# A change to a kernel

A Trainium2 kernel in raw Bass. Each change is traced through the code before it is run; then its result is given, and at the end why.

## The inputs

From the reference program:

~~~python
D_MODEL = 1024
BATCH = 1
SEQ = 1024
DEPTH = 2
DEC_BATCH = 8
DEC_SEQ = 8
PAST_LEN = 512
PAGE_SIZE = 128
N_META = 16
BLOCK = 128
N_EVEN = (DEPTH + 1) // 2
N_ODD = DEPTH // 2
H_A = 8
DH_A = 64
W_A = H_A * DH_A
SB_BIAS_LO = 5.0
SB_BIAS_HI = 9.0
H_B = 8
DH_B = 64
W_B = H_B * DH_B
R_DECAY = 64
R_ICLR = 64
R_GATE = 128
B_COLS = 3 * W_B + R_DECAY + R_ICLR + R_GATE
AB_COLS = 3 * W_A + B_COLS
H_C = 4
DK_C = 128
DV_C = 256
QK_C = H_C * DK_C
V_C = H_C * DV_C
CONV_W = 4
C_COLS = 2 * QK_C + V_C + 2 * H_C + V_C
D_FF = math.ceil(8 * D_MODEL / 3 / 256) * 256
RMS_EPS = 1e-6
GN_EPS = 64e-5
kernel_name = 'sb_rwkv7_mlstm_hybrid_step'
~~~

The reference program's inputs, by name, type and shape:

~~~text
x_prompt: float32 [1, 1024, 1024]
x_sample: float32 [8, 8, 1024]
cache_k: float32 [1, 40, 128, 8, 64]
cache_v: float32 [1, 40, 128, 8, 64]
page_table: int32 [8, 4]
state_wkv: float32 [1, 8, 8, 64, 64]
state_shift: float32 [1, 8, 1792]
state_mlstm_c: float32 [1, 8, 4, 128, 256]
state_mlstm_n: float32 [1, 8, 4, 128]
state_mlstm_m: float32 [1, 8, 4]
state_conv: float32 [1, 8, 3, 1024]
meta_tokens: float32 [16, 1024]
g_mix_pre: float32 [2, 1024]
g_mix_post: float32 [2, 1024]
g_ffn_pre: float32 [2, 1024]
g_ffn_post: float32 [2, 1024]
w_in_ab: float32 [1, 1024, 3328]
w_out_ab: float32 [1, 1024, 1024]
sb_bias: float32 [1, 8]
rwkv_mu: float32 [1, 1792]
rwkv_w0: float32 [1, 512]
rwkv_w_decay_up: float32 [1, 64, 512]
rwkv_a0: float32 [1, 512]
rwkv_w_iclr_up: float32 [1, 64, 512]
rwkv_w_gate_up: float32 [1, 128, 512]
rwkv_k_k: float32 [1, 512]
rwkv_k_a: float32 [1, 512]
rwkv_r_k: float32 [1, 512]
rwkv_ln_w: float32 [1, 512]
rwkv_ln_b: float32 [1, 512]
w_in_c: float32 [1, 1024, 3080]
conv_w: float32 [1, 4, 1024]
conv_b: float32 [1, 1024]
mlstm_b_i: float32 [1, 4]
mlstm_b_f: float32 [1, 4]
mlstm_norm_w: float32 [1, 1024]
w_out_c: float32 [1, 1024, 1024]
w_ffn_gate: float32 [2, 1024, 2816]
w_ffn_up: float32 [2, 1024, 2816]
w_ffn_down: float32 [2, 2816, 1024]
~~~

## The kernel

This version passes the check below. Parts that the changes do not touch are left out, as marked.

~~~python
from contextlib import ExitStack
from itertools import accumulate
from math import exp
import concourse.bass as bass
from concourse import mybir
ALU = mybir.AluOpType
ACT = mybir.ActivationFunctionType
F32 = mybir.dt.float32
F32R = mybir.dt.float32r
I32 = mybir.dt.int32
ds = bass.ds
P = 128
D_MODEL = 1024
KT = D_MODEL // P
N_META, SEQ = 16, 1024
TP = N_META + SEQ
NSEQ, LSEQ = 8, 8
TS = NSEQ * LSEQ
T = TP + TS
NCH = 3
CW = T // NCH
NH, DH = 8, 64
NPAIR = NH // 2
B_TILES = 14
# ... lines 25 to 28 left out
RMS_EPS, GN_EPS = 1e-6, 64e-5
# ... lines 30 to 32 left out
TILES = [(0, N_META)] + [(N_META + P * j, P) for j in range(SEQ // P)] + [(TP, TS)]
def chunk(c):
    return slice(c * CW, (c + 1) * CW)
class Stage:
    def __init__(self, nc, name):
        self.nc, self.name, self.ctx, self.semaphores = nc, name, ExitStack(), []
# ... lines 39 to 50 left out
        for sem in self.semaphores:
            self.nc.release_semaphore(sem)
        return done
    def sb(self, name, shape, dt=F32):
        return self.ctx.enter_context(self.nc.sbuf_tensor(f"{self.name}_{name}", shape, dt))
    def sem(self, name):
        self.semaphores.append(self.nc.alloc_semaphore(name=f"{self.name}_{name}"))
        return self.semaphores[-1]
    def sems(self, name, n):
        return [self.sem(f"{name}{k}") for k in range(n)]
    def pool_dma_sem(self, name):
        return self.nc.alloc_semaphore(name=f"{self.name}_{name}")
    def block(self):
        return self.ctx.enter_context(self.nc.Block())
EXP_LN_SET = 6
def load_exp_ln(nc, act):
    act.add_instruction(mybir.InstLoadActFuncSet(act_func_set_id=EXP_LN_SET, name=nc.get_next_instruction_name(),
                                                 engine=mybir.EngineType.Activation))
class Steps:
    def __init__(self, *names):
        self.names = names
        self.at = {n: k for k, n in enumerate(names)}
        assert len(self.at) == len(names)
    def __call__(self, name, i=0):
        return i * len(self.names) + (self.at[name] + 2)
    def before(self, i):
# ... lines 77 to 83 stand in the diff
        ("earlier", 1.0, 0.0, ALU.is_gt, -1, 1),
# ... lines 85 to 93 stand in the diff
                pool.memset(c[name][:, :], value).then_inc(filled, 1)
            pool.memset(c["ones"][:, :], 1.0).then_inc(filled, 1)
            pool.memset(c["neg_ones"][:, :], -1.0).then_inc(filled, 1)
            pool.memset(c["pair_ones"][:, :], 0.0).then_inc(filled, 1)
            pool.wait_ge(filled, len(built) + 3)
# ... lines 99 to 106 left out
            pool.affine_select(out=same, in_=c["ones"][0:TS, 0:TS].rearrange("r (b t) -> r b t", t=LSEQ),
                               compare_op=ALU.is_ge, fill=0.0, base=0, pattern=[[-LSEQ, NSEQ], [0, LSEQ]],
                               channel_multiplier=1).then_inc(made, 1)
            pool.wait_ge(made, len(built) + 3)
            pool.affine_select(out=same, in_=same, compare_op=ALU.is_ge, fill=0.0, base=LSEQ - 1,
                               pattern=[[LSEQ, NSEQ], [0, LSEQ]], channel_multiplier=-1).then_inc(made, 1)
            pool.wait_ge(made, len(built) + 4)
            for m in ("earlier", "up_to", "later_row"):
# ... lines 115 to 237 stand in the diff
        self.eps, self.eps_set = s.sb("sum_eps", [P, 1]), s.sem("sum_eps_set")
        self.squared, self.added, self.summed = s.sem("y_squared"), s.sem("y_sq_added"), s.sem("y_summed")
        self.weighed, self.log_done, self.exp_done, self.rstd_done = (s.sem(n) for n in
                                                                      ("y_weighed", "y_log", "y_exp", "y_rstd"))
    def on_pool(self, pool):
        pool.memset(self.eps[:, :], RMS_EPS).then_inc(self.eps_set, 1)
    def on_tensor(self, pe):
        for ch in range(NCH):
            pe.wait_ge(self.added, (KT - 1) * NCH - (NCH - 1 - ch))
            pe.matmul(self.banks(ch), self.c["ones"][:, :], self.ysum[:, chunk(ch)], start=True, stop=True
                      ).then_inc(self.summed, 1)
    def on_act(self, act):
        act.wait_ge(self.eps_set, 1)
        for ch in range(NCH):
# ... lines 252 to 276 left out
class Added:
    def __init__(self, src, y, rstd, post, pre, hi, lo):
        self.src, self.y, self.rstd, self.post, self.pre, self.hi, self.lo = src, y, rstd, post, pre, hi, lo
    def enter(self, s, c, bank):
        self.c, self.bank = c, bank
        self.eps, self.eps_set = s.sb("x_eps", [P, 1]), s.sem("x_eps_set")
        self.scaled, self.added = s.sem("y_scaled"), s.sem("x_added")
        self.hi_done, self.lo_done, self.sq_done = s.sem("x_hi_done"), s.sem("x_lo_done"), s.sem("x_sq_done")
        self.summed, self.log_done, self.rstd_done = s.sem("x_summed"), s.sem("x_log"), s.sem("x_rstd")
        self.order = [(ch, k) for ch in range(NCH) for k in range(KT)]
    def on_pool(self, pool):
        pool.memset(self.eps[:, :], RMS_EPS).then_inc(self.eps_set, 1)
    def on_act(self, act, between):
# ... lines 290 to 292 left out
        def root(ch):
            at = self.rstd[:, chunk(ch)]
            act.wait_ge(self.summed, ch + 1)
            act.activation(at, self.bank, ACT.Ln, bias=self.eps[:, 0:1], scale=1.0 / D_MODEL).then_inc(self.log_done, 1)
            act.wait_ge(self.log_done, ch + 1)
            act.activation(at, at, ACT.Exp, scale=-0.5).then_inc(self.rstd_done, 1)
        LAG = 3
        act.wait_ge(self.eps_set, 1)
        for n, (ch, k) in enumerate(self.order):
# ... lines 302 to 344 left out
def three_passes(pe, out, w_hi, w_lo, x_hi, x_lo, first, last):
    pe.matmul(out, w_hi, x_hi, start=first, stop=False)
    pe.matmul(out, w_hi, x_lo, start=False, stop=False)
    return pe.matmul(out, w_lo, x_hi, start=False, stop=last)
def project_qkv(nc, name, c, x, w, store, edge, conv_w, conv_b, conv_state, conv_in):
# ... lines 350 to 352 left out
    W = PAD + TP + NSEQ * SEQ_W
# ... lines 354 to 356 left out
        w_raw = s.sb("w_raw", [P, 2, KT, P])
        w_hi, w_lo = s.sb("w_hi", [P, 2, KT, P], F32R), s.sb("w_lo", [P, 2, KT, P], F32R)
# ... lines 359 to 361 left out
        ps = s.ctx.enter_context(nc.psum_tensor(f"{name}_ps", [P, 2, 3, 512], F32))
        sum_ps = s.ctx.enter_context(nc.psum_tensor(f"{name}_sum_ps", [P, 512], F32))
        conv_ps = s.ctx.enter_context(nc.psum_tensor(f"{name}_conv_ps", [P, 512], F32))
        raw_in, hi_done, lo_done = s.sems("raw_in", 2), s.sems("hi_done", 2), s.sems("lo_done", 2)
        unit_done, copied = s.sems("unit_done", 2), s.sems("copied", 2)
# ... lines 367 to 371 left out
        hi, lo = x.hi, x.lo
        x.enter(s, c, sum_ps[:, 0:CW])
        w_tiles = w.rearrange("(k p) n -> p k n", p=P)
        samples_at = PAD + TP
        block = s.block()
# ... lines 377 to 380 left out
            def load(i, p):
                sp.dma_start(w_raw[:, p, :, :], w_tiles[:, :, ds(i * 256 + p * P, P)]).then_inc(raw_in[p], 16)
# ... lines 383 to 396 left out
            def split(i, p):
                act.wait_ge(raw_in[p], (i + 1) * 16)
                act.wait_ge(unit_done[p], i * 3 + 1)
                act.activation(w_hi[:, p, :, :], w_raw[:, p, :, :], ACT.Copy).then_inc(hi_done[p], 1)
# ... lines 401 to 438 left out
            def split(i, p):
                dve.wait_ge(hi_done[p], i + 1)
                dve.tensor_tensor(w_lo[:, p, :, :], w_raw[:, p, :, :], w_hi[:, p, :, :].bitcast(F32),
                                  ALU.subtract).then_inc(lo_done[p], 1)
# ... lines 443 to 539 left out
def project_heads(nc, name, c, hi, lo, w, mix, rstd, move=None):
    n = KT // 2
    with Stage(nc, name) as s:
        w_raw = s.sb("w_raw", [P, 2, KT, P])
        w_hi, w_lo = s.sb("w_hi", [P, 2, KT, P], F32R), s.sb("w_lo", [P, 2, KT, P], F32R)
        ysum, sq = s.sb("ysum", [P, T]), s.sb("sq", [P, 2, T])
        ps = s.ctx.enter_context(nc.psum_tensor(f"{name}_ps", [P, 2, 3, 512], F32))
        raw_in, hi_done, lo_done = s.sems("raw_in", 2), s.sems("hi_done", 2), s.sems("lo_done", 2)
        unit_done, copied = s.sems("unit_done", 2), s.sems("copied", 2)
        x_hi_done, x_lo_done, moved = s.sem("x_hi_done"), s.sem("x_lo_done"), s.sem("moved")
        sums = Sums(s, c, ysum, rstd, lambda ch: ps[:, 0, ch, 0:CW])
        w_tiles = w.rearrange("(k p) n -> p k n", p=P)
        units = [(u // 2, u % 2) for u in range(KT)]
        block = s.block()
# ... lines 554 to 564 left out
        def _(pool):
            sums.on_pool(pool)
        @block.scalar
        def _(act):
            def split(u):
                i, p = units[u]
                act.wait_ge(raw_in[p], (i + 1) * 16)
                if i:
                    act.wait_ge(unit_done[p], i * 3)
                act.activation(w_hi[:, p, :, :], w_raw[:, p, :, :], ACT.Copy).then_inc(hi_done[p], 1)
# ... lines 575 to 598 left out
            def split(u):
                i, p = units[u]
                dve.wait_ge(hi_done[p], i + 1)
                dve.tensor_tensor(w_lo[:, p, :, :], w_raw[:, p, :, :], w_hi[:, p, :, :].bitcast(F32),
                                  ALU.subtract).then_inc(lo_done[p], 1)
# ... lines 604 to 645 left out
def ffn(nc, name, c, x, w_gate, w_up, w_down, acc):
    with Stage(nc, name) as s:
        w_raw = s.sb("w_raw", [P, 2, KT, P])
        w_hi, w_lo = s.sb("w_hi", [P, 3, KT, P], F32R), s.sb("w_lo", [P, 3, KT, P], F32R)
        gate, h = s.sb("gate", [P, NCH, CW]), s.sb("h", [P, NCH, CW])
        h_hi, h_lo = s.sb("h_hi", [P, 2, T], F32R), s.sb("h_lo", [P, 2, T], F32R)
        ps = s.ctx.enter_context(nc.psum_tensor(f"{name}_ps", [P, 8, 512], F32))
        SLABS = 6
        raw_in, w_hi_done, w_lo_done = s.sems("raw_in", SLABS), s.sems("w_hi_done", SLABS), s.sems("w_lo_done", SLABS)
# ... lines 655 to 661 left out
        hi, lo = x.hi, x.lo
        x.enter(s, c, ps[:, 7, 0:CW])
        ysum = w_raw[:, :, :, :].rearrange("p x k n -> p (x k n)")[:, 0:T]
        sums = Sums(s, c, ysum, x.rstd, lambda ch: ps[:, ch, 0:CW], by=h)
        tiles = {0: w_gate.rearrange("(k p) n -> p k n", p=P), 1: w_up.rearrange("(k p) n -> p k n", p=P)}
        block = s.block()
# ... lines 668 to 676 left out
        def _(pool):
            x.on_pool(pool)
            sums.on_pool(pool)
        @block.scalar
        def _(act):
            def split(i, m):
                act.wait_ge(raw_in[m], (i + 1) * 16)
                done, per_pass, value = slot_free[m]
                act.wait_ge(done, i * per_pass + (value + 1))
                act.activation(w_hi[:, m % 3, :, :], w_raw[:, m % 2, :, :], ACT.Copy).then_inc(w_hi_done[m], 1)
# ... lines 687 to 730 left out
            def split(i, m):
                dve.wait_ge(w_hi_done[m], i + 1)
                dve.tensor_tensor(w_lo[:, m % 3, :, :], w_raw[:, m % 2, :, :], w_hi[:, m % 3, :, :].bitcast(F32),
                                  ALU.subtract).then_inc(w_lo_done[m], 1)
# ... lines 735 to 866 left out
def store_added(nc, c, xT, y, rstd, post, o):
    with Stage(nc, "store") as s:
        y_out = s.sb("y_out", [P, 2, D_MODEL])
        ps = s.ctx.enter_context(nc.psum_tensor("store_ps", [P, 8, 512], F32))
        scaled, added = s.sem("scaled"), s.sem("added")
        turned, copied, stored = s.sem("turned"), s.sem("copied"), s.sems("stored", 2)
        block = s.block()
        dst = [o["y_prompt"][0, P * j:P * j + P, :] for j in range(SEQ // P)] \
# ... lines 875 to 906 left out
        def _(act):
            for n, (_, rows) in enumerate(TILES[1:]):
                if n >= 2:
                    act.wait_ge(stored[n % 2], 16 * (n // 2))
                for half in range(2):
                    u = 2 * n + half
                    act.wait_ge(turned, u + 1)
                    act.activation(y_out[0:rows, n % 2, half * 512:half * 512 + 512], ps[0:rows, u % 8, :], ACT.Copy
                                   ).then_inc(copied, 1)
        @block.sync
        def _(sp):
            n_tiles = len(TILES) - 1
            for n, (_, rows) in enumerate(TILES[1:]):
                sp.wait_ge(copied, 2 * n + 2)
# ... lines 921 to 946 stand in the diff
        ps = s.ctx.enter_context(nc.psum_tensor(f"{name}_ps", [P, n, P], F32))
        turned, copied, stored = s.sem("turned"), s.sem("copied"), s.sem("stored")
        block = s.block()
        @block.tensor
        def _(pe):
            for k in range(n):
                pe.transpose(ps[0:rows, k, :], src[:, k, :], c["ident"][:, :]).then_inc(turned, 1)
        @block.vector
        def _(dve):
            dve.wait_ge(turned, n)
            dve.tensor_copy(out[:, :], ps[0:rows, :, :].rearrange("r k n -> r (k n)")).then_inc(copied, 1)
        @block.sync
        def _(sp):
            sp.wait_ge(copied, 1)
# ... lines 961 to 971 stand in the diff
    EXTRAS.append([(f"vT{ch}", f"bonus{ch}") for ch in range(NCH)])
    bank_of = {EXTRAS[j][ch][0]: (NCH * j + ch) % 2 for j in range(5) for ch in range(NCH)}
# ... lines 974 to 990 left out
    PE, ACTS, DVE = Steps(*extra_order), Steps(*act_n), Steps(*dve_n)
    evicted_by = {n: (DVE, f"norm_max{n[4]}") if n[:4] == "norm" else (DVE, n) if n[:5] == "bonus" else
# ... lines 993 to 999 stand in the diff
        k_tok, v_tok = s.sb("k_tok", [P, len(TILES), P]), s.sb("v_tok", [P, len(TILES), P])
        up_w, gate_w = s.sb("up_w", [P, P]), s.sb("gate_w", [P, P])
# ... lines 1002 to 1007 left out
        al_ro, be_ka, raw, norm = xT[:, 0:2, :], xT[:, 2:4, :], xT[:, 4:7, :], xT[:, 7, :]
        log_w, iclr, gate, cum = (mix[:, k, :] for k in range(4))
# ... lines 1010 to 1016 stand in the diff
        pe_done, act_done, dve_done = s.sem("pe_done"), s.sem("act_done"), s.sem("dve_done")
# ... lines 1018 to 1024 stand in the diff
        def vec(name):
# ... lines 1026 to 1042 stand in the diff
                    sp.dma_start(pars[:, k, :], vec(name)).then_inc(params_in, 16)
                for k in range(3):
                    sp.dma_start(pars[:, MU_R + k, :], vec("rwkv_mu")[:, 4 * k:4 * k + 4]).then_inc(params_in, 16)
# ... lines 1046 to 1049 left out
            for i in range(NPAIR):
                for j in range(1, 6):
                    load(nth(i, j), j % 2, slice((i + COLS[j]) * P, (i + COLS[j] + 1) * P))
                load(nth(i, 6), 0, slice((i + COLS[0] + 1) * P, (i + COLS[0] + 2) * P))
                if i + 1 < NPAIR:
                    sp.wait_ge(pe_done, PE("gate2", i))
# ... lines 1056 to 1062 stand in the diff
            pool.sem_inc(saved, 1)
            def store(dst, src, done=stored):
                pool.dma_start(dst, src).then_inc(done, 16)
# ... lines 1066 to 1091 left out
        def _(pe):
            def unit_chunk(u, slot, ch):
                for k in range(KT):
                    mm = three_passes(pe, ps[:, slot, ch, in_bank], w_hi[:, slot, k, :], w_lo[:, slot, k, :],
                                      hi[:, k, chunk(ch)], lo[:, k, chunk(ch)], k == 0, k == KT - 1)
                mm.then_inc(unit_done[slot], 1)
            def small_product(i, name, w, moving):
                ch, bank = int(name[-1]), bank_of[name]
                pe.matmul(extra[:, bank, in_bank], w, moving[:, chunk(ch)], start=True, stop=True).then_inc(pe_done, 1)
            def turn(name, src):
                q, bank = int(name[-1]), bank_of[name]
# ... lines 1103 to 1114 left out
            def extra_product(i, name):
# ... lines 1116 to 1136 left out
                elif what == "kT":
                    if ch == 0:
                        pe.wait_ge(copied[1], (nth(i, 3) + 1) * 3)
                    turn(name, out_sb[:, 1, :])
                else:
# ... lines 1142 to 1160 stand in the diff
                    pe.wait_ge(lo_done[slot], u + 1)
                    pe.wait_ge(copied[slot], u * 3)
# ... lines 1163 to 1167 left out
        def _(act):
            def step(ins):
                ins.then_inc(act_done, 1)
            def split(u, slot):
                act.wait_ge(raw_in[slot], (u + 1) * 16)
                act.wait_ge(unit_done[slot], u * 3)
                act.activation(w_hi[:, slot, :, :], w_raw[:, slot, :, :], ACT.Copy).then_inc(hi_done[slot], 1)
# ... lines 1175 to 1181 left out
            def first_split(slot):
                act.wait_ge(raw_in[slot], 16)
                act.activation(w_hi[:, slot, :, :], w_raw[:, slot, :, :], ACT.Copy).then_inc(hi_done[slot], 1)
# ... lines 1185 to 1187 left out
            def tokens(i, name, dst):
                q, bank = int(name[-1]), bank_of[name]
                act.wait_ge(pe_done, PE(name, i))
                if q < 2:
                    step(act.activation(dst[:, 4 * q:4 * q + 4, :], extra[:, bank, :].rearrange("r (k n) -> r k n", n=P),
                                        ACT.Copy))
                else:
# ... lines 1195 to 1204 stand in the diff
                if slot == 0:
                    split(1, 0)
                copy_edge(0, slot, slice(at, at + 1))
# ... lines 1208 to 1259 left out
        def _(dve):
            def step(ins):
                ins.then_inc(dve_done, 1)
            def split(u, slot):
                dve.wait_ge(hi_done[slot], u + 1)
                dve.tensor_tensor(w_lo[:, slot, :, :], w_raw[:, slot, :, :], w_hi[:, slot, :, :].bitcast(F32),
                                  ALU.subtract).then_inc(lo_done[slot], 1)
# ... lines 1267 to 1274 left out
                                         ).then_inc(done, 1)
            def mixed(i, k, u, slot, before):
                dve.wait_ge(copied[slot], (u + 1) * 3)
# ... lines 1278 to 1287 stand in the diff
            shifted(low_rank[:, :], out_sb[:, 0, :], mu2[:, 0:1], slice(12, 13), once_dve, 0)
            dve.wait_ge(copied[1], 3)
            dve.wait_ge(once_dve, 4)
            shifted(gate_in[:, :], out_sb[:, 1, :], mu2[:, 1:2], slice(13, 14), once_dve, 4)
            dve.tensor_scalar(pars[:, KEEP, :], pars[:, K_A, :], -1.0, 1.0, ALU.mult, ALU.add).then_inc(once_dve, 1)
# ... lines 1293 to 1361 left out
class FirstPair:
    def __init__(self, nc, ctx, prep):
        self.prep = prep
        self.al_ro, self.be_ka, self.v_feat = (
            ctx.enter_context(nc.sbuf_tensor(f"ahead_{name}", shape, F32))
            for name, shape in (("al_ro", [P, 2, 2, T]), ("be_ka", [P, 2, 2, T]), ("v_feat", [P, 2, T])))
        self.loaded = [nc.alloc_semaphore(name=f"ahead_loaded{slot}") for slot in range(2)]
    def of_pair(self, i, k, n):
        return self.prep[(i * 6 + k) * P:(i * 6 + k + n) * P, :].rearrange("(x p) t -> p x t", p=P)
    def load(self, sp, i):
        sp.dma_start(self.be_ka[:, i % 2, :, :], self.of_pair(i, 2, 2)).then_inc(self.loaded[i % 2], 16)
        sp.dma_start(self.al_ro[:, i % 2, :, :], self.of_pair(i, 0, 2)).then_inc(self.loaded[i % 2], 16)
        sp.dma_start(self.v_feat[:, i % 2:i % 2 + 1, :], self.of_pair(i, 4, 1)).then_inc(self.loaded[i % 2], 16)
def attention_sample(nc, c, proj, v_new, cache_k, cache_v, page_table, bias, mix, block_drams, ahead,
                     edge, shift_prompt, shift_sample):
    W = NSEQ * NH * LSEQ
    with Stage(nc, "atts") as s:
        q, k_new = s.sb("q", [P, NPAIR, TS]), s.sb("k_new", [P, NPAIR, TS])
        q_diag = s.sb("q_diag", [P, NPAIR, NSEQ, 2, LSEQ])
        WIN = 2 * NH * LSEQ
# ... lines 1382 to 1392 left out
        sum_ps = s.ctx.enter_context(nc.psum_tensor("atts_sum_ps", [P, W], F32))
# ... lines 1394 to 1400 left out
        turned, kT_done = s.sem("turned"), s.sem("kT_done")
        EDGES = (8, B_TILES - 8)
        shift_out = s.sb("shift_out", [NSEQ + 1, EDGES[0] * P])
        shift_ps = s.ctx.enter_context(nc.psum_tensor("atts_shift_ps", [P, EDGES[0], P], F32))
        edges_turned, edges_copied, edges_stored = s.sem("edges_turned"), s.sem("edges_copied"), s.pool_dma_sem("edges_stored")
        edges_saved = s.sem("edges_saved")
        z_mm, z_scaled, z_capped, exp_done, log_done, sp_max = (
            s.sem(n) for n in ("z_mm", "z_scaled", "z_capped", "exp_done", "log_done", "sp_max"))
# ... lines 1409 to 1411 left out
        block = s.block()
# ... lines 1413 to 1629 left out
BLOCK = 16
# ... lines 1631 to 1634 left out
        half = size // 2
# ... lines 1636 to 1658 left out
        rows = BLOCK - 1 - k
        of = scratch[:, 0:rows * k].rearrange("z (i j) -> z i j", j=k)
# ... lines 1661 to 1668 left out
BLOCKS = 4 * P // BLOCK
# ... lines 1670 to 1672 left out
def attention_and_rwkv(nc, c, a, o, qk_in, v_tokens, bias, early, carry, mix, strict_d, t_d, u_d):
    PARTS = [[9, 0], [1, 2], [3, 4], [5, 6], [7, 8]]
    NT, NG = len(TILES), len(PARTS)
    SAMPLE, LAST = 9, 8
# ... lines 1677 to 1691 left out
        tiles = groups[g]
# ... lines 1693 to 1708 left out
        tiles = []
        for N in groups[g - 1]:
# ... lines 1711 to 1714 left out
    at = r_steps.index(("strict", 1)) + 1
# ... lines 1716 to 1728 left out
        at = r_steps.index(("s", NT * i + LAST)) + 1
# ... lines 1730 to 1743 left out
    first = [n == 0 or steps[n - 1][7] for n in range(NS)]
# ... lines 1745 to 1818 left out
    PE, ACTS, DVE = Steps(*pe_n), Steps(*act_n), Steps(*dve_n)
# ... lines 1820 to 1836 left out
        blocks, turned = s.sb("blocks", [BLOCKS, BLOCK * BLOCK]), s.sb("turned", [BLOCKS, BLOCK * BLOCK])
# ... lines 1838 to 1848 left out
        ps = s.ctx.enter_context(nc.psum_tensor("rwkv_ps", [P, 5, 512], F32))
# ... lines 1850 to 1855 left out
        sp_, later, w = s.sb("sp", [P, 2, G]), s.sb("later", [P, 3, G]), s.sb("w", [P, 2, G])
        att = s.ctx.enter_context(nc.psum_tensor("attp_ps", [P, 3, G], F32))
        Z, LOG, O = 0, 1, 2
        in_bank = slice(0, CW)
        bias_in, q_loaded, k_loaded, v_loaded = s.sem("bias_in"), s.sems("q_loaded", 2), s.sems("k_loaded", 2), s.sems("v_loaded", 2)
        z_mm, z_scaled, z_capped, exp_done, log_done = (s.sem(n) for n in
                                                        ("z_mm", "z_scaled", "z_capped", "exp_done", "log_done"))
        sp_done, summed, later_mm = (s.sem(n) for n in ("sp_done", "summed", "later_mm"))
# ... lines 1864 to 1871 left out
        block = s.block()
# ... lines 1873 to 1979 left out
            pool.tensor_scalar(not_earlier[:, :], c["earlier"][:, :], BIG, -BIG, ALU.mult, ALU.add).then_inc(once_zero, 1)
# ... lines 1981 to 2480 left out
                step(dve.scalar_tensor_tensor(out=state[:, :], in0=moved_in, scalar=scale, in1=c["pair_ones"][:, :],
                                              op0=ALU.mult, op1=ALU.mult))
# ... lines 2483 to 2599 left out
    DVE = Steps(*dve_n)
    hi, lo = x.hi, x.lo
    with Stage(nc, "og") as s:
        w_raw = s.sb("w_raw", [P, 2, KT, P])
        w_hi, w_lo = s.sb("w_hi", [P, 2, KT, P], F32R), s.sb("w_lo", [P, 2, KT, P], F32R)
        out_sb = s.sb("out_sb", [P, 2, T])
        g_all, g_in = s.sb("g_all", [P, KT, 64]), s.sb("g_in", [P, KT, 2 * HC])
# ... lines 2607 to 2612 left out
        bias = s.sb("bias", [HC, 2])
# ... lines 2614 to 2631 left out
            def load(u):
                i, p = units[u]
                if i:
                    sp.wait_ge(w_lo_done[p], i)
                sp.dma_start(w_raw[:, p, :, :], tiles[:, :, u * P:u * P + P]).then_inc(raw_in[p], 16)
# ... lines 2637 to 2723 left out
            def split(u):
                i, p = units[u]
                act.wait_ge(raw_in[p], (i + 1) * 16)
                if i:
                    act.wait_ge(unit_done[p], i * 3)
                act.activation(w_hi[:, p, :, :], w_raw[:, p, :, :], ACT.Copy).then_inc(w_hi_done[p], 1)
# ... lines 2730 to 2770 left out
            def split(u):
                i, p = units[u]
                dve.wait_ge(w_hi_done[p], i + 1)
                dve.tensor_tensor(w_lo[:, p, :, :], w_raw[:, p, :, :], w_hi[:, p, :, :].bitcast(F32), ALU.subtract
                                  ).then_inc(w_lo_done[p], 1)
# ... lines 2776 to 3362 left out
def program(nc, a, o):
    dram = lambda name, shape: nc.dram_tensor(name, shape, F32).ap()
    qk_ab, prep = dram("qk_ab", [2 * NPAIR * P, T]), dram("rwkv_prep", [NPAIR * 6 * P, T])
# ... lines 3366 to 3368 left out
    with ExitStack() as whole:
        def sb(ctx, name, shape, dt=F32):
            return ctx.enter_context(nc.sbuf_tensor(name, shape, dt))
        c = {n: sb(whole, n, [P, P]) for n in CONSTANTS} | {n: sb(whole, n, [TS, TS]) for n in SAMPLE_CONSTANTS}
        mix = sb(whole, "mix", [P, KT, T])
        gains = sb(whole, "gains", [P, 2 * len(GAINS), KT])
# ... lines 3375 to 3383 stand in the diff
            with ExitStack() as ctx:
                hi, lo = parts(ctx, f"heads{layer}")
                project_heads(nc, f"out{layer}", c, hi, lo, w_out, mix, rstd, move=move)
            with ExitStack() as ctx:
                hi, lo = parts(ctx, f"ffn_in{layer}")
# ... lines 3389 to 3405 stand in the diff
                             a["cache_v"][0], a["page_table"], a["sb_bias"], mix, block_drams, ahead,
                             edge, o["shift_prompt"][0], o["shift_sample"][0])
            attention_and_rwkv(nc, c, a, o, qk_ab, v_tokens, a["sb_bias"], ahead, carry, mix, *block_drams)
        xT = sb(whole, "xT", [P, KT, T])
        rstd = sb(whole, "rstd", [P, T])
        output_and_ffn(0, a["w_out_ab"][0], xT, rstd, move=(xT[:, :, :], x_dram))
        with ExitStack() as layer:
            edge = sb(layer, "conv_edge", [P, QK_TILES, NSEQ + 1, CONV_W - 1])
# ... lines 3414 to 3418 left out
            with ExitStack() as ctx:
                hi, lo = parts(ctx, "pre1")
# ... lines 3421 to 3459 left out
~~~

## The check

Each version is built for the chip and then run in the instruction-level simulator with its race detector on. The run must end, and the outputs must be finite and agree with the reference within bounds. A version can fail by a data race, a semaphore race, a deadlock, NaN or inf, wrong values, a read of memory that it has not written, or a refusal by the build. The simulator fills memory that was never written with NaN and refuses most reads of bytes that still belong to an earlier tile.

## Change 1, to the kernel above

~~~diff
--- before.py
+++ after.py
@@ -77,7 +77,10 @@
         return i * len(self.names) + 1
 def part_waits(engine, parted):
     engine.sem_inc(parted, 1)
-def constants(nc, c):
+CONSTANTS = ("ident", "neg_tri", "earlier", "up_to", "later_row", "ones", "neg_ones", "pair_ones")
+SAMPLE_CONSTANTS = ("same_seq", "same_seq_earlier", "same_seq_up_to", "same_seq_later_row")
+GAINS = ("g_mix_pre", "g_mix_post", "g_ffn_pre", "g_ffn_post")
+def load_tokens(nc, c, a, xT, gains, rstd, shift_in, first_weights):
     built = [
         ("ident", 0.0, 1.0, ALU.not_equal, 1, -1),
         ("neg_tri", -1.0, 0.0, ALU.is_ge, 1, -1),
@@ -85,9 +88,35 @@
         ("up_to", 1.0, 0.0, ALU.is_ge, -1, 1),
         ("later_row", 1.0, 0.0, ALU.is_gt, 1, -1),
     ]
-    with Stage(nc, "const") as s:
-        filled, made = s.sem("filled"), s.sem("made")
+    N = len(TILES)
+    LAST_OF = [max(n for n, (at, _) in enumerate(TILES) if at < (ch + 1) * CW) for ch in range(NCH)]
+    with Stage(nc, "load") as s:
+        x_in, shift_src = s.sb("x_in", [P, N, D_MODEL]), s.sb("shift_src", [NSEQ, B_TILES * P])
+        sq, ysum, eps = s.sb("sq", [P, 2, KT, P]), s.sb("ysum", [P, T]), s.sb("eps", [P, 1])
+        ps = s.ctx.enter_context(nc.psum_tensor("load_ps", [P, 3, KT, P], F32))
+        sum_ps = s.ctx.enter_context(nc.psum_tensor("load_sum_ps", [P, 512], F32))
+        shift_ps = s.ctx.enter_context(nc.psum_tensor("load_shift_ps", [P, 512], F32))
+        shift_turns = shift_ps[:, 0:B_TILES * NSEQ].rearrange("p (k b) -> p k b", b=NSEQ)
+        filled, made, eps_set = s.sem("filled"), s.sem("made"), s.sem("eps_set")
+        loaded, shift_loaded, gains_in = s.sems("loaded", N), s.sem("shift_loaded"), s.sem("gains_in")
+        turned, low_copied, high_copied, squared = (s.sem(k) for k in ("turned", "low_copied", "high_copied", "squared"))
+        halved, added, summed, log_done, rstd_done = (s.sem(k) for k in ("halved", "added", "summed", "log_done", "rstd_done"))
+        shift_turned, shift_copied = s.sem("shift_turned"), s.sem("shift_copied")
         block = s.block()
+        src = ([a["meta_tokens"]] + [a["x_prompt"][0, P * j:P * j + P, :] for j in range(SEQ // P)]
+               + [a["x_sample"].rearrange("s t d -> (s t) d")])
+        @block.sync
+        def _(sp):
+            for n, (_, rows) in enumerate(TILES):
+                sp.dma_start(x_in[0:rows, n, :], src[n]).then_inc(loaded[n], 16)
+            sp.dma_start(shift_src[:, :], a["state_shift"][0]).then_inc(shift_loaded, 16)
+            first_weights(sp)
+            with nc.allow_non_contiguous_dma("columns of gains"):
+                for k, name in enumerate(GAINS):
+                    for layer in range(2):
+                        sp.dma_start(gains[:, 2 * k + layer, :], a[name][layer].rearrange("(k p) -> p k", p=P)
+                                     ).then_inc(gains_in, 16)
+            sp.wait_ge(gains_in, 16 * 2 * len(GAINS))
         @block.gpsimd
         def _(pool):
             for n, (name, value, _, _, _, _) in enumerate(built):
@@ -115,123 +144,95 @@
                 pool.tensor_tensor(c["same_seq_" + m][:, :], c["same_seq"][:, :], c[m][0:TS, 0:TS], ALU.mult
                                    ).then_inc(made, 1)
             pool.wait_ge(made, len(built) + 7)
-CONSTANTS = ("ident", "neg_tri", "earlier", "up_to", "later_row", "ones", "neg_ones", "pair_ones")
-SAMPLE_CONSTANTS = ("same_seq", "same_seq_earlier", "same_seq_up_to", "same_seq_later_row")
-GAINS = ("g_mix_pre", "g_mix_post", "g_ffn_pre", "g_ffn_post")
-def load_tokens(nc, c, a, xT, gains):
-    with Stage(nc, "load") as s:
-        x_in = s.sb("x_in", [P, 2, D_MODEL])
-        loaded, turned, copied, gains_in = s.sems("loaded", 2), s.sem("turned"), s.sem("copied"), s.sem("gains_in")
-        ps = s.ctx.enter_context(nc.psum_tensor("load_ps", [P, 8, 512], F32))
-        block = s.block()
-        src = ([a["meta_tokens"]] + [a["x_prompt"][0, P * j:P * j + P, :] for j in range(SEQ // P)]
-               + [a["x_sample"].rearrange("s t d -> (s t) d")])
-        @block.sync
-        def _(sp):
-            for n, (_, rows) in enumerate(TILES):
-                if n >= 2:
-                    sp.wait_ge(turned, 2 * (n - 1))
-                sp.dma_start(x_in[0:rows, n % 2, :], src[n]).then_inc(loaded[n % 2], 16)
-            with nc.allow_non_contiguous_dma("columns of gains"):
-                for k, name in enumerate(GAINS):
-                    for layer in range(2):
-                        sp.dma_start(gains[:, 2 * k + layer, :], a[name][layer].rearrange("(k p) -> p k", p=P)
-                                     ).then_inc(gains_in, 16)
-            sp.wait_ge(gains_in, 16 * 2 * len(GAINS))
+            pool.memset(eps[:, :], RMS_EPS).then_inc(eps_set, 1)
         @block.tensor
         def _(pe):
+            def total(ch):
+                pe.wait_ge(added, LAST_OF[ch] + 1)
+                if ch:
+                    pe.wait_ge(log_done, ch)
+                pe.matmul(sum_ps[:, 0:CW], c["ones"][:, :], ysum[:, chunk(ch)], start=True, stop=True).then_inc(summed, 1)
+            pe.wait_ge(made, 1)
             for n, (_, rows) in enumerate(TILES):
-                pe.wait_ge(loaded[n % 2], 16 * (n // 2 + 1))
-                for half in range(2):
-                    bank = (2 * n + half) % 8
-                    if 2 * n + half >= 8:
-                        pe.wait_ge(copied, 2 * n + half - 7)
-                    for k in range(4):
-                        t = pe.transpose(ps[:, bank, k * P:k * P + rows],
-                                         x_in[0:rows, n % 2, (4 * half + k) * P:(4 * half + k + 1) * P],
-                                         c["ident"][0:rows, 0:rows])
-                    t.then_inc(turned, 1)
+                pe.wait_ge(loaded[n], 16)
+                if n >= 3:
+                    pe.wait_ge(low_copied, n - 2)
+                    pe.wait_ge(high_copied, n - 2)
+                    pe.wait_ge(squared, n - 2)
+                for k in range(KT):
+                    mm = pe.transpose(ps[:, n % 3, k, 0:rows], x_in[0:rows, n, k * P:k * P + P], c["ident"][0:rows, 0:rows])
+                mm.then_inc(turned, 1)
+                if n == LAST_OF[0] + 3:
+                    pe.wait_ge(filled, len(built) + 3)
+                    total(0)
+            total(1)
+            pe.wait_ge(shift_loaded, 16)
+            for k in range(B_TILES):
+                mm = pe.transpose(shift_turns[:, k, :], shift_src[:, k * P:k * P + P], c["ident"][0:NSEQ, 0:NSEQ])
+            mm.then_inc(shift_turned, 1)
+            total(2)
+        @block.scalar
+        def _(act):
+            def root(ch):
+                at = rstd[:, chunk(ch)]
+                act.wait_ge(summed, ch + 1)
+                act.activation(at, sum_ps[:, 0:CW], ACT.Ln, bias=eps[:, 0:1], scale=1.0 / D_MODEL).then_inc(log_done, 1)
+                act.wait_ge(log_done, ch + 1)
+                act.activation(at, at, ACT.Exp, scale=-0.5).then_inc(rstd_done, 1)
+            load_exp_ln(nc, act)
+            act.wait_ge(eps_set, 1)
+            for n, (at, rows) in enumerate(TILES):
+                act.wait_ge(turned, n + 1)
+                act.activation(xT[:, KT // 2:KT, at:at + rows], ps[:, n % 3, KT // 2:KT, 0:rows], ACT.Copy).then_inc(high_copied, 1)
+                if n >= 2:
+                    act.wait_ge(added, n - 1)
+                act.activation(sq[:, n % 2, :, 0:rows], ps[:, n % 3, :, 0:rows], ACT.Square).then_inc(squared, 1)
+                if n == LAST_OF[0] + 4:
+                    root(0)
+            root(1)
+            root(2)
         @block.vector
         def _(dve):
+            def add_squares(n):
+                at, rows = TILES[n]
+                v = sq[:, n % 2, :, 0:rows]
+                dve.wait_ge(squared, n + 1)
+                dve.tensor_tensor(v[:, 0:4], v[:, 0:4], v[:, 4:8], ALU.add).then_inc(halved, 1)
+                dve.wait_ge(halved, 2 * n + 1)
+                dve.tensor_tensor(v[:, 0:2], v[:, 0:2], v[:, 2:4], ALU.add).then_inc(halved, 1)
+                dve.wait_ge(halved, 2 * n + 2)
+                dve.tensor_tensor(ysum[:, at:at + rows].unsqueeze(1), v[:, 0:1], v[:, 1:2], ALU.add).then_inc(added, 1)
             for n, (at, rows) in enumerate(TILES):
-                for half in range(2):
-                    bank = (2 * n + half) % 8
-                    dve.wait_ge(turned, 2 * n + half + 1)
-                    dve.tensor_copy(xT[:, 4 * half:4 * half + 4, at:at + rows],
-                                    ps[:, bank, :].rearrange("p (k t) -> p k t", k=4)[:, :, 0:rows]
-                                    ).then_inc(copied, 1)
+                dve.wait_ge(turned, n + 1)
+                dve.tensor_copy(xT[:, 0:KT // 2, at:at + rows], ps[:, n % 3, 0:KT // 2, 0:rows]).then_inc(low_copied, 1)
+                if n:
+                    add_squares(n - 1)
+            add_squares(N - 1)
+            dve.wait_ge(shift_turned, 1)
+            dve.tensor_copy(shift_in[:, :, :], shift_turns).then_inc(shift_copied, 1)
 class Operand:
     def __init__(self, src, gain, hi, lo, scratch):
-        self.src, self.gain, self.hi, self.lo, self.scratch = src, gain, hi, lo, scratch
+        self.src, self.gain, self.hi, self.lo = src, gain, hi, lo
         self.rstd, self.y = scratch[:, 1, :], scratch[:, 2:4, :]
-    def enter(self, s, c, banks):
-        self.nc, self.c, self.banks = s.nc, c, banks
-        self.hi_done, self.lo_done = s.sem("x_hi_done"), s.sem("x_lo_done")
-        if self.gain is not None:
-            self.g, self.eps = s.sb("gain", [P, KT]), s.sb("eps", [P, 1])
-            self.g_in, self.eps_set, self.sq_done, self.added = (s.sem(n) for n in
-                                                                 ("gain_in", "eps_set", "sq_done", "sq_added"))
-            self.summed, self.log_done, self.rstd_done, self.scaled = (s.sem(n) for n in
-                                                                       ("sq_summed", "log_done", "rstd_done", "scaled"))
-    def on_sync(self, sp):
-        if self.gain is not None:
-            with self.nc.allow_non_contiguous_dma("a column of gains"):
-                sp.dma_start(self.g[:, :], self.gain.rearrange("(k p) -> p k", p=P)).then_inc(self.g_in, 16)
-    def on_pool(self, pool):
-        if self.gain is not None:
-            pool.memset(self.eps[:, :], RMS_EPS).then_inc(self.eps_set, 1)
-    def squares_on_act(self, act):
-        if self.gain is not None:
-            load_exp_ln(self.nc, act)
-            for k in range(KT):
-                act.activation(self.scratch[:, k, :], self.src[:, k, :], ACT.Square).then_inc(self.sq_done, 1)
-    def parts_on_act(self, act):
-        plain = self.gain is None
-        if not plain:
-            act.wait_ge(self.eps_set, 1)
-            for ch in range(NCH):
-                act.wait_ge(self.summed, ch + 1)
-                act.activation(self.rstd[:, chunk(ch)], self.banks(ch), ACT.Ln, bias=self.eps[:, 0:1],
-                               scale=1.0 / D_MODEL).then_inc(self.log_done, 1)
-            for ch in range(NCH):
-                act.wait_ge(self.log_done, ch + 1)
-                act.activation(self.rstd[:, chunk(ch)], self.rstd[:, chunk(ch)], ACT.Exp, scale=-0.5
-                               ).then_inc(self.rstd_done, 1)
+    def enter(self, s):
+        self.hi_done, self.lo_done, self.scaled = s.sem("x_hi_done"), s.sem("x_lo_done"), s.sem("x_scaled")
+    def parts_on_act(self, act, between):
         for k in range(KT):
-            if not plain:
-                act.wait_ge(self.scaled, k + 1)
-            act.activation(self.hi[:, k, :], self.src[:, k, :] if plain else self.y[:, k % 2, :], ACT.Copy
-                           ).then_inc(self.hi_done, 1)
-    def on_tensor(self, pe):
-        if self.gain is not None:
-            pe.wait_ge(self.added, KT - 1)
-            for ch in range(NCH):
-                pe.matmul(self.banks(ch), self.c["ones"][:, :], self.scratch[:, 0, chunk(ch)], start=True, stop=True
-                          ).then_inc(self.summed, 1)
-    def sum_on_dve(self, dve):
-        if self.gain is not None:
-            for k in range(1, KT):
-                dve.wait_ge(self.sq_done, k + 1)
-                if k > 1:
-                    dve.wait_ge(self.added, k - 1)
-                dve.tensor_tensor(self.scratch[:, 0, :], self.scratch[:, 0, :], self.scratch[:, k, :], ALU.add
-                                  ).then_inc(self.added, 1)
-    def parts_on_dve(self, dve):
-        plain = self.gain is None
-        if not plain:
-            dve.wait_ge(self.g_in, 16)
-            dve.wait_ge(self.rstd_done, NCH)
+            act.wait_ge(self.scaled, k + 1)
+            act.activation(self.hi[:, k, :], self.y[:, k % 2, :], ACT.Copy).then_inc(self.hi_done, 1)
+            between(k)
+    def parts_on_dve(self, dve, between):
         for k in range(KT + 1):
-            if not plain and k < KT:
+            if k < KT:
                 if k >= 2:
                     dve.wait_ge(self.lo_done, k - 1)
-                dve.scalar_tensor_tensor(out=self.y[:, k % 2, :], in0=self.src[:, k, :], scalar=self.g[:, k:k + 1],
+                dve.scalar_tensor_tensor(out=self.y[:, k % 2, :], in0=self.src[:, k, :], scalar=self.gain[:, k:k + 1],
                                          in1=self.rstd, op0=ALU.mult, op1=ALU.mult).then_inc(self.scaled, 1)
+            between(k)
             if k:
                 dve.wait_ge(self.hi_done, k)
-                y = self.src[:, k - 1, :] if plain else self.y[:, (k - 1) % 2, :]
-                dve.tensor_tensor(self.lo[:, k - 1, :], y, self.hi[:, k - 1, :].bitcast(F32), ALU.subtract
-                                  ).then_inc(self.lo_done, 1)
+                dve.tensor_tensor(self.lo[:, k - 1, :], self.y[:, (k - 1) % 2, :], self.hi[:, k - 1, :].bitcast(F32),
+                                  ALU.subtract).then_inc(self.lo_done, 1)
 class Sums:
     def __init__(self, s, c, ysum, rstd, banks, by=None):
         self.c, self.ysum, self.rstd, self.banks, self.by = c, ysum, rstd, banks, by
@@ -921,26 +922,6 @@
                 sp.dma_start(dst[n], y_out[0:rows, n % 2, :]).then_inc(stored[n % 2], 16)
             for q in range(2):
                 sp.wait_ge(stored[q], 16 * ((n_tiles - q + 1) // 2))
-def rows_to_features(nc, name, c, pieces, n, rows, dst):
-    with Stage(nc, name) as s:
-        src = s.sb("src", [P, n * P])
-        ps = s.ctx.enter_context(nc.psum_tensor(f"{name}_ps", [P, n, P], F32))
-        loaded, turned, copied = s.sem("loaded"), s.sem("turned"), s.sem("copied")
-        block = s.block()
-        @block.sync
-        def _(sp):
-            for at, piece in pieces:
-                sp.dma_start(src[at:at + piece.shape[0], :], piece).then_inc(loaded, 16)
-        @block.tensor
-        def _(pe):
-            pe.wait_ge(loaded, 16 * len(pieces))
-            for k in range(n):
-                pe.transpose(ps[:, k, 0:rows], src[0:rows, k * P:k * P + P], c["ident"][0:rows, 0:rows]
-                             ).then_inc(turned, 1)
-        @block.vector
-        def _(dve):
-            dve.wait_ge(turned, n)
-            dve.tensor_copy(dst[:, :, :], ps[:, :, 0:rows]).then_inc(copied, 1)
 def features_to_rows(nc, name, c, src, n, rows, pieces):
     with Stage(nc, name) as s:
         out = s.sb("out", [rows, n * P])
@@ -961,11 +942,19 @@
             for at, piece in pieces:
                 sp.dma_start(piece, out[at:at + piece.shape[0], :]).then_inc(stored, 16)
             sp.wait_ge(stored, 16 * len(pieces))
-def project_and_prepare(nc, c, a, o, x, xT, x_dram, qk_out, prep, edge, shift_in, carry, mix):
+class FirstWeights:
+    LOW, GATE_IN = 24, 25
+    def __init__(self, nc, ctx, w):
+        self.tiles = w.rearrange("(k p) n -> p k n", p=P)
+        self.raw = ctx.enter_context(nc.sbuf_tensor("first_w_raw", [P, 2, KT, P], F32))
+        self.loaded = [nc.alloc_semaphore(name=f"first_w_in{slot}") for slot in range(2)]
+    def load(self, sp):
+        for slot, tile in enumerate((self.LOW, self.GATE_IN)):
+            sp.dma_start(self.raw[:, slot, :, :], self.tiles[:, :, tile * P:tile * P + P]).then_inc(self.loaded[slot], 16)
+def project_and_prepare(nc, c, a, o, x, xT, x_dram, qk_out, prep, edge, shift_in, carry, mix, first):
     COLS = (12, 16, 20, 4, 8, 0)
     MID = P // 2 - 1
-    LOW, GATE_IN = 24, 25
-    w_tiles = a["w_in_ab"][0].rearrange("(k p) n -> p k n", p=P)
+    w_tiles, w_raw, raw_in = first.tiles, first.raw, first.loaded
     ends = slice(TP - LSEQ, T)
     full = TILES[1:-1]
     EXTRAS = [[(f"{what}{ch}",) for ch in range(NCH)] for what in ("decay", "iclr", "gate", "norm", "kT")]
@@ -993,7 +982,6 @@
                   (ACTS, "kT2s") if n == "kT2" else (ACTS, "vT2s") if n == "vT2" else (ACTS, n) for n in extra_order}
     STORES = 10
     with Stage(nc, "ab") as s:
-        w_raw = s.sb("w_raw", [P, 2, KT, P])
         w_hi, w_lo = s.sb("w_hi", [P, 2, KT, P], F32R), s.sb("w_lo", [P, 2, KT, P], F32R)
         out_sb = s.sb("out_sb", [P, 2, T])
         low_rank, gate_in, tmp = s.sb("low_rank", [P, T]), s.sb("gate_in", [P, T]), s.sb("tmp", [P, T])
@@ -1010,7 +998,7 @@
         ps = s.ctx.enter_context(nc.psum_tensor("ab_ps", [P, 2, 3, 512], F32))
         extra = s.ctx.enter_context(nc.psum_tensor("prep_ps", [P, 2, 512], F32))
         in_bank = slice(0, CW)
-        raw_in, hi_done, lo_done = s.sems("raw_in", 2), s.sems("hi_done", 2), s.sems("lo_done", 2)
+        hi_done, lo_done = s.sems("hi_done", 2), s.sems("lo_done", 2)
         unit_done, copied = s.sems("unit_done", 2), s.sems("copied", 2)
         moved, params_in, up_in = s.sem("moved"), s.sem("params_in"), s.sem("up_in")
         once_pool, once_dve, once_act, edge_done = s.sem("once_pool"), s.sem("once_dve"), s.sem("once_act"), s.sem("edge_done")
@@ -1018,7 +1006,7 @@
         saved = s.sem("saved")
         k_stored, stored = s.pool_dma_sem("k_stored"), s.pool_dma_sem("stored")
         hi, lo = x.hi, x.lo
-        x.enter(s, c, lambda ch: ps[:, 1, ch, in_bank])
+        x.enter(s)
         block = s.block()
         def nth(i, j):
             return i * 3 + (1 + j // 2)
@@ -1026,17 +1014,13 @@
             return a[name][0].rearrange("(k p) -> p k", p=P)
         @block.sync
         def _(sp):
-            x.on_sync(sp)
             def load(u, slot, tile):
-                if u is not None:
-                    sp.wait_ge(lo_done[slot], u)
+                sp.wait_ge(lo_done[slot], u)
                 sp.dma_start(w_raw[:, slot, :, :], w_tiles[:, :, tile]).then_inc(raw_in[slot], 16)
             def load_up(to):
                 sp.dma_start(up_w[0:64, :], a["rwkv_w_decay_up"][0][:, to]).then_inc(up_in, 16)
                 sp.dma_start(up_w[64:128, :], a["rwkv_w_iclr_up"][0][:, to]).then_inc(up_in, 16)
                 sp.dma_start(gate_w[:, :], a["rwkv_w_gate_up"][0][:, to]).then_inc(up_in, 16)
-            load(None, 0, slice(LOW * P, LOW * P + P))
-            load(None, 1, slice(GATE_IN * P, GATE_IN * P + P))
             with nc.allow_non_contiguous_dma("columns of parameters"):
                 for k, name in ((W0, "rwkv_w0"), (A0, "rwkv_a0"), (K_K, "rwkv_k_k"), (K_A, "rwkv_k_a"),
                                 (R_K, "rwkv_r_k"), (LN_B, "rwkv_ln_b")):
@@ -1056,7 +1040,6 @@
                     load_up(slice((i + 1) * P, (i + 2) * P))
         @block.gpsimd
         def _(pool):
-            x.on_pool(pool)
             pool.memset(reset[:, :], 1.0).then_inc(once_pool, 1)
             pool.wait_ge(once_pool, 1)
             pool.memset(reset[:, 0:TS:LSEQ], 0.0).then_inc(once_pool, 1)
@@ -1142,19 +1125,17 @@
                     if ch == 0:
                         pe.wait_ge(copied[0], (nth(i, 4) + 1) * 3)
                     turn(name, out_sb[:, 0, :])
-            x.on_tensor(pe)
             pe.sem_inc(pe_done, 1)
-            pe.wait_ge(lo_done[0], 1)
             for k in range(KT):
                 pe.wait_ge(x.lo_done, k + 1)
-                for ch in range(NCH):
-                    mm = three_passes(pe, ps[:, 0, ch, in_bank], w_hi[:, 0, k, :], w_lo[:, 0, k, :],
-                                      hi[:, k, chunk(ch)], lo[:, k, chunk(ch)], k == 0, k == KT - 1)
-                    if k == KT - 1:
-                        mm.then_inc(unit_done[0], 1)
-            pe.wait_ge(lo_done[1], 1)
-            for ch in range(NCH):
-                unit_chunk(0, 1, ch)
+                for slot in range(2):
+                    if k == 0:
+                        pe.wait_ge(lo_done[slot], 1)
+                    for ch in range(NCH):
+                        mm = three_passes(pe, ps[:, slot, ch, in_bank], w_hi[:, slot, k, :], w_lo[:, slot, k, :],
+                                          hi[:, k, chunk(ch)], lo[:, k, chunk(ch)], k == 0, k == KT - 1)
+                        if k == KT - 1:
+                            mm.then_inc(unit_done[slot], 1)
             with pe.Fori(0, NPAIR) as i:
                 for j in range(6):
                     u, slot = nth(i, j), j % 2
@@ -1195,10 +1176,8 @@
                     for k, rows in ((0, N_META), (1, TS)):
                         step(act.activation(dst[0:rows, 8 + k, :], extra[0:rows, bank, k * P:k * P + P], ACT.Copy))
             act.sem_inc(act_done, 1)
-            x.squares_on_act(act)
             first_split(0)
-            x.parts_on_act(act)
-            first_split(1)
+            x.parts_on_act(act, lambda k: first_split(1) if k == 0 else None)
             for slot, at in ((0, 12), (1, 13)):
                 for ch in range(NCH):
                     copy_out(0, slot, ch)
@@ -1278,10 +1257,7 @@
                 dve.wait_ge(dve_done, before)
                 shifted(raw[:, k, :], out_sb[:, slot, :], par[:, MU_R + k, :], ds(i + 4 * k, 1), dve_done, before)
             dve.sem_inc(dve_done, 1)
-            x.sum_on_dve(dve)
-            split(0, 0)
-            x.parts_on_dve(dve)
-            split(0, 1)
+            x.parts_on_dve(dve, lambda k: split(0, k) if k < 2 else None)
             dve.wait_ge(params_in, 160)
             split(1, 0)
             dve.wait_ge(copied[0], 3)
@@ -3375,9 +3351,6 @@
         def gain(name, layer):
             return gains[:, 2 * GAINS.index(name) + layer, :]
         x_dram = dram("x_saved", [D_MODEL, T]).rearrange("(k p) t -> p k t", p=P)
-        def operand(ctx, name, src, gain):
-            hi, lo = sb(ctx, f"{name}_hi", [P, KT, T], F32R), sb(ctx, f"{name}_lo", [P, KT, T], F32R)
-            return Operand(src, gain, hi, lo, mix)
         def parts(ctx, name):
             return sb(ctx, f"{name}_hi", [P, KT, T], F32R), sb(ctx, f"{name}_lo", [P, KT, T], F32R)
         def output_and_ffn(layer, w_out, xT, rstd, move=None):
@@ -3389,17 +3362,17 @@
                 x = Added(xT, mix, rstd, gain("g_mix_post", layer), gain("g_ffn_pre", layer), hi, lo)
                 ffn(nc, f"ffn{layer}", c, x, a["w_ffn_gate"][layer], a["w_ffn_up"][layer],
                     a["w_ffn_down"][layer], mix)
-        constants(nc, c)
         with ExitStack() as layer:
             carry = sb(layer, "carry", [P, NPAIR, 17])
             edge = sb(layer, "shift_edge", [P, B_TILES, NSEQ + 1])
             with ExitStack() as ctx:
                 shift_in = sb(ctx, "shift_in", [P, B_TILES, NSEQ])
-                rows_to_features(nc, "shift_in", c, [(0, a["state_shift"][0])], B_TILES, NSEQ, shift_in)
+                first = FirstWeights(nc, ctx, a["w_in_ab"][0])
                 xT = sb(ctx, "xT0", [P, KT, T])
-                load_tokens(nc, c, a, xT, gains)
-                x = operand(ctx, "pre0", xT, a["g_mix_pre"][0])
-                project_and_prepare(nc, c, a, o, x, xT, x_dram, qk_ab, prep, edge, shift_in, carry, mix)
+                load_tokens(nc, c, a, xT, gains, mix[:, 1, :], shift_in, first.load)
+                hi, lo = parts(ctx, "pre0")
+                x = Operand(xT, gain("g_mix_pre", 0), hi, lo, mix)
+                project_and_prepare(nc, c, a, o, x, xT, x_dram, qk_ab, prep, edge, shift_in, carry, mix, first)
             v_tokens = o["v_prompt"][0, 0].rearrange("t h d -> t (h d)")
             ahead = FirstPair(nc, layer, prep)
             attention_sample(nc, c, qk_ab, o["v_sample"][0].rearrange("b t h d -> (b t) (h d)"), a["cache_k"][0],
~~~

### Trace

1. The diff, hunk by hunk.
- Hunk 1: the name tuples move up; `constants` becomes the head of `load_tokens`.
- Hunk 2: one stage "load" with `x_in` [P, 10, 1024], `sq`, `ysum`, `eps`; PSUM `load_ps` [P, 3, 8, 128], `sum_ps`, `shift_ps`; semaphores `loaded[0..9]`, `turned`, `low_copied`, `high_copied`, `squared`, `halved`, `added`, `summed`, `log_done`; sync also issues `first_weights`.
- Hunk 3: new PE, ACT and DVE programs (transposes, copies, squares, rstd, shift); `Operand` loses its norm work and reads `gain` from SBUF.
- Hunk 4: `rows_to_features` removed.
- Hunks 5 to 7: `FirstWeights` owns `w_raw` and `raw_in`.
- Hunks 8 to 13: stage "ab" drops the first loads and the norm calls; the PE first unit interleaves both slots; the splits move into `between`.
- Hunks 14 and 15: `program` passes `mix[:, 1, :]` as `rstd`.

2. PSUM space. `load_ps` is 3 × 8 × 128 × 4 = 12288 bytes per partition, six banks; `sum_ps` and `shift_ps` take one bank each. Eight banks in all, which fits exactly. With a bank-aligned start, slot s holds bank 2s for k = 0..3 and bank 2s+1 for k = 4..7. Each transpose writes at most 128 columns inside one bank.

3. SBUF in "load". `x_in` 40960, `shift_src` 7168, `sq` 8192, `ysum` 4416, `xT` 35328, `mix` 35328, `first_w_raw` 8192, constants about 5 KiB. About 146 KiB, far below the limit, since `hi` and `lo` are allocated after the stage. In "ab", `w_raw` only moves its owner.

4. Indices. TILES start at 0, 16, 144, 272, 400, 528, 656, 784, 912, 1040; T = 1104, CW = 368. `LAST_OF` = [3, 6, 9]. `total(0)` is issued after tile 6, `root(0)` after tile 7. Chunk 0 covers columns 0..367, all inside tiles 0..3, and `added` ≥ 4 covers them. Chunk 1 ends at 735 inside tile 6 (656..783), met by `added` ≥ 7; chunk 2 needs `added` ≥ 10, the final count.

5. Constants inside the same stage. PE waits `made` ≥ 1 before using `ident`, the first entry of `built`; the lines that increment `made` for it are left out. `ones` is guarded by `pe.wait_ge(filled, len(built) + 3)`, the full count 8.

6. Reuse of a PSUM slot. Tile 3 reuses slot 0 and waits `low_copied`, `high_copied`, `squared` ≥ 1, all three readers of tile 0. Tile 9 waits for 7, the readers of tile 6 in slot 0. The write side is closed.

7. Readers of one slot against each other. After `turned` reaches n+1:
- DVE: `dve.tensor_copy(xT[:, 0:KT // 2, ...], ps[:, n % 3, 0:KT // 2, 0:rows])` reads bank 2s, all 128 partitions.
- ACT first: the Copy of `ps[:, n % 3, KT // 2:KT, 0:rows]` reads bank 2s+1, a different bank, so this pair is clean.
- ACT next: `act.activation(sq[:, n % 2, :, 0:rows], ps[:, n % 3, :, 0:rows], ACT.Square)` reads k = 0..7, banks 2s and 2s+1.
Does anything order the Square against the DVE copy of bank 2s? Before it ACT waits only on `eps_set`, `turned` and, for n ≥ 2, `added` ≥ n−1. For n = 0 and 1 no DVE semaphore is waited on at all. For n = 2, `added` ≥ 1 comes from `add_squares(0)`, which DVE issues after the copy of tile 1 and before the copy of tile 2. In general `added` = n−1 precedes the copy of tile n in DVE order. ACT never waits on `low_copied`; only PE does. On the DVE side, `squared` ≥ n+1 is waited in `add_squares(n)`, after the copy of tile n. The Trainium skill, "PSUM — Partial Sum Buffer", states that two engines on one bank and quadrant at once collide, a ScalarE read with a VectorE read included. The two reads of bank 0 for tile 0 are unordered, and so on every tile: a PSUM bank conflict.

8. `sq` and `ysum`. The Square of tile n overwrites `sq[:, n % 2]` after `added` ≥ n−1, the last read of tile n−2. The three adds are chained by `halved` (1, 2 for n = 0; 19, 20 for n = 9). All inputs start at partition 0, and shapes match: [P, 4, rows], [P, 2, rows], [P, 1, rows].

9. Deadlock in "load"? `total(0)` needs `added` ≥ 4, which needs `turned` ≥ 5 and `squared` ≥ 4, both reachable before PE stands at tile 6. PE tile 9 needs `squared` ≥ 7, issued by ACT before `root(0)`. `total(1)` needs `log_done` ≥ 1 from `root(0)`, after the Square of tile 7, which needs `turned` ≥ 8 and `added` ≥ 6. `total(2)` needs `log_done` ≥ 2 from `root(1)`, fed by `summed` ≥ 2. DVE reaches `shift_turned` last. No cycle forms.

10. `sum_ps` and `shift_ps`. Each matmul waits for the previous Ln, and each Ln for `summed`. The 14 shift transposes write 112 columns of their own bank, and DVE reads after `shift_turned`, attached to the last one.

11. Stage "ab". `rstd` is `scratch[:, 1, :]` = `mix[:, 1, :]`, the bytes written in "load". `gains` is awaited by sync with 16 × 8 = 128. `first.loaded[slot]` reaches 16 from one DMA each and `first_split` waits for 16; later loads keep the counts (u+1)·16. Whether stage exit touches these semaphores lies in lines left out; `FirstPair` allocates its own in the same form. Order: ACT split 0, `hi` 0 (needs `scaled` 1), split 1; DVE scales k = 0, `split(0, 0)`, scales k = 1, `split(0, 1)`, `lo` 0. From DVE, `hi_done[1]` needs only `scaled` ≥ 1, so the chain resolves. PE uses six separate banks with `start` at k = 0, and slot 1 no longer hosts the sums.

12. Weighing. Space, counts and the later stage close. The fault that remains is step 7: the ACT Square and the DVE copy read the same PSUM bank with no semaphore between them, from tile 0 of the first stage, on every schedule as far as ordering goes. It comes before any value reaches an output. The one doubt is whether the detector treats two reads of a bank as a conflict; the hardware rule quoted does. The forecast is a race report on bank 0 of `load_ps`.

Verdict before the run: it fails with a data race (chance of passing: 14 in 100).

### Result

The version failed with a data race.

~~~text
PsumBankConflict: PSUM bank conflict (core 0): Activation READ(load_ps) and the earlier DVE READ(load_ps) both use PSUM bank 0, partitions 0-31, and nothing orders them: the earlier instruction is DVE instruction #1 and engine Activation is only synchronized with DVE instructions through #0.
Prior Instruction I-301 : DVE TensorCopy wait:S[load_turned]>=1 out=[dt.float32@xT0_set:[[8832, 128], [1104, 4], [1, 16]]] in=[dt.float32@load_ps_set:[[3072, 128], [128, 4], [1, 16]]]  update:S[load_low_copied]++1
Current Instruction I-250 : ACT Activation out=[dt.float32@load_sq_set:[[2048, 128], [128, 8], [1, 16]]] in=[dt.float32@load_ps_set:[[3072, 128], [128, 8], [1, 16]], 0, 1, 0] func=ActivationFunctionType.Square  update:S[load_squared]++1
  F
~~~

## Trying a fix

Step 7 already found this fault. ACT's Square, I-250, reads all eight `k` of `load_ps`; DVE's TensorCopy I-301 reads bank 0. ACT is synchronized with DVE only through #0. The Square must wait until that tile's `low_copied` has arrived.

~~~diff
--- before.py
+++ after.py
@@ -187,4 +187,5 @@
                 if n >= 2:
                     act.wait_ge(added, n - 1)
+                act.wait_ge(low_copied, n + 1)
                 act.activation(sq[:, n % 2, :, 0:rows], ps[:, n % 3, :, 0:rows], ACT.Square).then_inc(squared, 1)
                 if n == LAST_OF[0] + 4:
~~~

With `low_copied` at n + 1 the copy of tile n has finished before the Square starts, and the next copy in that slot follows PE's wait on `squared`. No cycle forms: DVE's copy of tile n needs `turned` and, through `add_squares(n - 2)`, only `squared` at n - 1. ACT's high Copy keeps to the other bank. What remains is a second fault in stage "ab" or in left-out lines, such as those at the stage's exit. Chance of passing: 85 in 100.

The patched version passed the check.

The run confirms that the ordering is enough for the simulator; the patched version was not run on a chip. The patch cures the fault. It gives up the overlap of the Square with DVE's low copy of the same tile, also for the high half, which DVE does not read. A wait on `squared` ≥ n + 1 before that copy is another place: the Square needs only `added` ≥ n - 1, which comes earlier in DVE's order.

## Why change 1 failed

The rule that decides is in the Trainium skill, "PSUM — Partial Sum Buffer": two engines on one bank and quadrant at once collide, read against read included. By that page a chip would be harmed where the reads overlap: status 1004 and mostly wrong data for the readers. Before the change DVE alone read `load_ps`, and ACT took its squares from `self.src` in SBUF, in stage "ab".

The trace in hindsight. Step 7 decided it and its conclusion holds, as do the bank layout of step 2 and the absence of a cycle in step 9. The list of ACT's waits in step 7 leaves out those of `root(0)`, on `summed` and `log_done`, which come before the Squares of tiles 8 and 9; they do not order these Squares after DVE's copies of the same tiles. Step 3 miscounts its total: the sizes that it lists add to 144704 bytes, about 141 KiB (about 143 KiB with the small tensors that it omits), not 146 KiB; its conclusion that the stage fits still stands. The message settles the doubt of step 12, since the detector counts two reads as a conflict. Step 5 rested on left-out lines for the increment of `made`, and step 11 on left-out lines for stage exit and `first.loaded`; the patched version leaves both untouched, so the simulator accepts them. The trace named no second fault, and the run showed none.

To carry over. When a change gives a PSUM tensor a second reading engine, map each read's index range to banks and look for semaphore waits, direct or through a third engine, that order any two engines that share a bank and quadrant, reads against reads included. A common wait on the producer does not order the readers.
